# A change to a kernel

A Trainium2 kernel in raw Bass. Each change is traced through the code before it is run; then its result is given, and at the end why.

## The inputs

From the reference program:

~~~python
D_MODEL = 1024
BATCH = 1
SEQ = 256
DEPTH = 1
ATTN_HEAD_DIM = 64
ATTN_HEADS = D_MODEL // ATTN_HEAD_DIM
ATTN_KV_HEADS = ATTN_HEADS // 4
ATTN_GROUP = ATTN_HEADS // ATTN_KV_HEADS
WINDOW = 128
MLSTM_HEADS = 8
MLSTM_V_DIM = D_MODEL // MLSTM_HEADS
MLSTM_QK_DIM = MLSTM_V_DIM // 2
MLSTM_CHUNK = 64
CONV_WIDTH = 4
GATE_SOFTCAP = 15.0
D_FF = ((8 * D_MODEL // 3 + 127) // 128) * 128
FFN_RESIDUAL_WEIGHT = 0.5
NORM_EPS = 1e-6
SZ_AQ = ATTN_HEADS * ATTN_HEAD_DIM
SZ_AK = ATTN_KV_HEADS * ATTN_HEAD_DIM
SZ_AV = ATTN_KV_HEADS * ATTN_HEAD_DIM
SZ_MQ = MLSTM_HEADS * MLSTM_QK_DIM
SZ_MK = MLSTM_HEADS * MLSTM_QK_DIM
SZ_MV = MLSTM_HEADS * MLSTM_V_DIM
SZ_MO = MLSTM_HEADS * MLSTM_V_DIM
SZ_MI = MLSTM_HEADS
SZ_MF = MLSTM_HEADS
SZ_GATES = 2 * D_MODEL
F_OFFSET = SPLIT_POINTS[7]
IN_WIDTH = SPLIT_POINTS[8] + SZ_GATES
MEM_TOKENS = 256
EPS = 1e-6
GLA_HEADS = 4
GLA_DK = 64
GLA_DV = 128
GLA_GATE_RANK = 16
GLA_GATE_NORM = 16.0
GLA_CHUNK = 64
MLA_HEADS = 8
MLA_V = 64
def setup_inputs(seed=0):
    out = dict(first_inputs(seed))
    for name, value in second_inputs(seed + 1).items():
        if name != "x":
            out[name + "_2"] = value
    return out
def setup_inputs(seed=0):
    import zlib
    import numpy as np
    out = dict(_drawn_inputs(seed))
    spreads = {}
    factors = {'attn_sinks': 7.427,
     'mlstm_head_norm': 2.941,
     'norm_mix_2': 3.087,
     'gla_gate_b_2': 2.87,
     'gla_out_norm_2': 7.546,
     'mla_q_a_norm_2': 8.0,
     'mla_kv_a_norm_2': 8.0,
     'mla_q_norm_2': 8.0,
     'mla_k_norm_2': 8.0,
     'norm_xa_2': 8.0,
     'norm_mem_2': 8.0,
     'xa_q_norm_2': 8.0,
     'xa_k_norm_2': 8.0,
     'norm_ffn_2': 13.47,
     'ffn_conv_b_2': 18.749}
    for name, (base, spread) in spreads.items():
        noise = np.random.default_rng([zlib.crc32(name.encode()), seed]).standard_normal(out[name].shape)
        drawn = base * np.exp(spread * noise) if base else spread * noise
        out[name] = __import__('jax').numpy.asarray(drawn.astype(out[name].dtype))
    for name, factor in factors.items():
        out[name] = (out[name] * factor).astype(out[name].dtype)
    return out
~~~

## The kernel

This version passes the check below. Parts that the changes do not touch are left out, as marked.

~~~python
import numpy as np
import concourse.bass as bass
from concourse import mybir
from contextlib import ExitStack
P = 128
T = 256
TB = T // P
D = 1024
DC = D // P
FF = 2816
FC = FF // P
FP = FC // 2
# ... lines 13 to 15 left out
EPS = 1e-6
NEG = -1.0e30
C_ID, C_ONE = 0, 128
# ... lines 19 to 31 left out
STAGES = [("f1u", 22, 22), ("f1d", 8, 4), ("wq", 4, 4), ("wkv", 2, 2), ("wmqk", 4, 4), ("wmv", 4, 4),
          ("wmo", 4, 4), ("wg", 8, 8), ("pa", 4, 4), ("pm", 4, 4), ("wo", 4, 4), ("f2u", 22, 22), ("f2d", 8, 4),
          ("w2", 2, 2), ("ukv", 1, 0), ("uq", 1, 4), ("gg", 6, 6), ("xk", 2, 2),
# ... lines 35 to 41 left out
def shared_signals():
    kinds = [
        ("norm", ("hi", "lo"), (4, 4), [(f"n{k}", 1) for k in (1, 2, 3, 5, 6, 8)]),
        ("norm", ("sq", "ps", "ss"), (4, 3, 1), [(f"n{k}", 1) for k in (2, 3, 5, 6, 8)]),
        ("norm", ("sd", "rs"), (1, 1), [(f"n{k}", 1) for k in (1, 2, 3, 5, 8)]),
        ("norm", ("rc", "sp"), (1, 1), [(f"n{k}", 1) for k in (1, 2, 5)]),
        ("norm", ("hs",), (1,), [(f"n{k}", 1) for k in (3, 8)]),
        ("softmax", ("mx", "ex", "sc", "tp", "pt", "pv", "yo"), (4, 4, 1, 1, 1, 1, 1), [("at", 8), ("ml", 4), ("xa", 2)]),
        ("ff", ("hh", "hl", "si", "sr"), (1, 1, 1, 1), [("f1u", FP), ("f2u", FP), ("f3u", FP)]),
    ]
    found = {}
    for kind, signals, each, stages in kinds:
        for sig, n in zip(signals, each):
            base = 0
            for st, units in stages:
                found[f"{st}_{sig}"] = (f"{kind}_{sig}", base)
                base += n * units
    chains = {
        "mixer2_dve": [("e7", 1), ("mem_lo", 4), ("kpe", 1), ("la_lo", 1), ("rho2", 1), ("kv_e", 1), ("kv_rd", 1), ("akv", 1),
                       ("rho7", 1), ("k_ss", 4), ("k_ms", 1), ("gl_zr", 1), ("eq", 1), ("kt", 1), ("qt", 1), ("gl_cum", 2),
                       ("gl_d", 1), ("q_ss", 4), ("q_ms", 1), ("gl_am", 2), ("gl_S", 3), ("gl_ss", 2), ("gl_ms", 1),
                       ("gl_y", 2), ("e6", 1), ("xq_y", 2), ("xf_ms", 1)],
# ... lines 64 to 70 stand in the diff
    for sem, order in chains.items():
        base = 0
        for sig, n in order:
            found[sig] = (sem, base)
            base += n
    return found
SHARED = shared_signals()
WIDE = ("n3", "n8")
MIX = 20
def shape_constants():
    c = np.zeros((P, C_ALL), np.float32)
    i = np.arange(P)
    c[i, C_ID + i] = 1
    c[:, C_ONE:C_ONE + P] = 1
    q, k = i[:, None], i[None, :]
    c[:, C_PREV:C_PREV + P] = np.where(k > q, 0, NEG)
    c[:, C_OWN:C_OWN + P] = np.where(k <= q, 0, NEG)
    c[:, C_OWN2:C_OWN2 + P] = np.where(k <= q, 0, NEG)
    c[:, C_RESET:C_RESET + T] = np.arange(T) % 64 != 0
    c[:, C_GLA:C_GLA + P] = (q // 64 == k // 64) & (q <= k)
    for h in range(8):
        c[:, C_HOT + h * 8 + h] = 1
    c[:, C_INV:C_INV + 16] = np.float32(10000.0) ** (-np.arange(16).astype(np.float32) / np.float32(16))
    c[:, C_EPS] = EPS
    return c
def build(nc, A, consts, out):
    f32, f32r, i32 = mybir.dt.float32, mybir.dt.float32r, mybir.dt.int32
    ALU, ACT = mybir.AluOpType, mybir.ActivationFunctionType
    MUL, ADD, SUB, MAX, MIN = ALU.mult, ALU.add, ALU.subtract, ALU.max, ALU.min
    SLAB0, ACC0, SLABS = first_numbers()
    ctx = ExitStack()
    with ctx:
# ... lines 103 to 105 left out
        def S(name):
            name = SHARED.get(name, (name, 0))[0]
            if name not in sems:
                sems[name] = ctx.enter_context(nc.semaphore("s_" + name))
            return sems[name]
        def signal(name, count):
            return S(name), SHARED.get(name, (name, 0))[1] + count
# ... lines 113 to 118 left out
        xn = sb("xn", [P, DC, T])
# ... lines 120 to 139 left out
        vv = sb("vv", [P, 4])
# ... lines 141 to 236 left out
                cqh = sb("cqh", [P, 3, T], f32r, scope=s1)
# ... lines 238 to 263 left out
        Q = [ctx.enter_context(nc.psum_tensor(f"part{i}", [P, 512], f32)) for i in range(6)]
        ident = cst[:, C_ID:C_ID + P]
        ones = cst[:, C_ONE:C_ONE + P]
# ... lines 267 to 279 left out
        w0 = xn
# ... lines 281 to 285 left out
        ytok = xn[:, :, :].rearrange("p c t -> p (c t)").rearrange("p (b f) -> p b f", b=TB)
        xtok = ytok
        qsq = xn[:, :, :].rearrange("p (j c) t -> p j (c t)", c=2)
# ... lines 289 to 303 left out
        def acc_freed(eng, n, i=0):
            eng.wait_ge(*signal(f"acc_free{n % 2}", n // 2 + 1 + i))
# ... lines 306 to 322 left out
        EXTRA = {SLAB0["w2"]: "pe", SLAB0["uq"]: "uq", SLAB0["ukv"]: "ukv"}
# ... lines 324 to 328 left out
        def parts(kind, t, slot):
# ... lines 330 to 336 left out
            if kind == "uq":
                return [(w[:, 0:768], r[:, 0:768]), (w[:, 768:1536], r[:, 768:1536])]
            return [(w[:, 0:512], r[:, 0:512]), (w[:, 512:1024], r[:, 512:1024])]
        def split_hi(act, s, i=0, only=None):
            if s >= SLABS:
                return
            loaded(act, s, i)
            if s == VALUES:
                act.wait_ge(*signal("gates_in", 16))
            slot = s % 2
            if s in EXTRA:
                slab_used(act, s - 2)
                todo = parts(EXTRA[s], wh, slot)
                for n, (d, r) in enumerate(todo):
                    ins = nc.scalar.activation(d, r, ACT.Copy)
                ins.then_inc(S("w_hi"), 2)
                return
            nk, nw = shape_of(s)
            for half, (a, b) in enumerate(halves(nk)):
                if only is not None and half != only:
                    continue
                if s >= 2:
                    slab_used(act, s - 2, i, half if shape_of(s - 2) == (nk, nw) and s - 2 not in EXTRA else 1)
                nc.scalar.activation(wh[:, slot, a * nw:b * nw], raw[:, slot, a * nw:b * nw],
                                     ACT.Copy).then_inc(S("w_hi"), 1)
        def split_lo(dve, s, i=0, only=None):
            if s >= SLABS:
                return
            slot = s % 2
            if s in EXTRA:
                dve.wait_ge(*signal("w_hi", 2 * s + 2))
                for (d, r), (h, _) in zip(parts(EXTRA[s], wl, slot), parts(EXTRA[s], wh, slot)):
                    ins = nc.vector.tensor_tensor(d, r, f(h), SUB)
                ins.then_inc(S("w_lo"), 2)
                return
            nk, nw = shape_of(s)
            for half, (a, b) in enumerate(halves(nk)):
                if only is not None and half != only:
                    continue
                dve.wait_ge(*signal("w_hi", 2 * s + half + 1 + 4 * i))
                nc.vector.tensor_tensor(wl[:, slot, a * nw:b * nw], raw[:, slot, a * nw:b * nw],
                                        f(wh[:, slot, a * nw:b * nw]), SUB).then_inc(S("w_lo"), 1)
        block = ctx.enter_context(nc.Block())
        @block.sync
        def _(sp):
# ... lines 382 to 392 left out
            def load(s, i, src, kind=None):
# ... lines 394 to 398 left out
                elif kind == "uq":
                    d = raw[:, s % 2, 0:1536].rearrange("p (k c) -> p k c", k=2)
                elif kind == "ukv":
# ... lines 402 to 498 left out
            s0 = SLAB0["w2"]
# ... lines 500 to 502 left out
            load(SLAB0["uq"], 0, A["mla_w_uq_2"][0].rearrange("(k p) c -> p k c", p=P), "uq")
            for k, c in enumerate((J_V, J_K, J_Q, J_V + 256, J_OG, J_OG + 256)):
                load(SLAB0["gg"] + k, 0, win2[:, :, c:c + 256])
            kv = A["xa_w_kv_2"][0].rearrange("(k p) c -> p k c", p=P)
            many("xk", kv, 0)
            many("wo2", A["w_out_2"][0].rearrange("(k p) c -> p k c", p=P), 0)
            many("xq", A["xa_w_q_2"][0].rearrange("(k p) c -> p k c", p=P), 0)
            many("xv", kv, 512)
            xow = A["xa_w_o_2"][0].rearrange("(k p) c -> p k c", p=P)
            for k in range(2):
                load(SLAB0["xo"] + k, 0, xow[:, :, k * 512:(k + 1) * 512])
            feed_forward("f3u", "f3d", A["ffn_w_gate_2"][0], A["ffn_w_up_2"][0], A["ffn_w_down_2"][0])
            rows_out = out[0].rearrange("(b p) c -> p b c", p=P)
            for q in range(3):
                c = slice(q * 256, (q + 1) * 256)
                acc_freed(sp, ACC0["f3d"] + q)
                sp.dma_start(rows_out[:, :, c], xtok[:, :, c]).then_inc(S("stored"), 16)
            for b in range(TB):
                sp.wait_ge(*signal("res", b + 1))
                sp.dma_start(rows_out[:, b, 768:D], xtok[:, b, 768:D]).then_inc(S("stored"), 16)
            sp.wait_ge(*signal("stored", 16 * 5))
        @block.tensor
        def _(pe):
            mm = nc.tensor.matmul
            def normed_input(st):
# ... lines 528 to 544 stand in the diff
            def norm_spread(st):
                pe.wait_ge(*signal(st + "_rc", 1))
                last = 4 if st == "n5" else 2
                for n in range(last):
                    ins = mm(Q[0][:, n * P:(n + 1) * P], rcol[:, n:n + 1].broadcast_to([P, P]), ident,
                             start=n == 0, stop=n == last - 1, skip_group_check=True)
                ins.then_inc(S(st + "_sp"), 1)
            def rows_of_x():
                acc_freed(pe, ACC0["xo"] + 2)
                acc_freed(pe, ACC0["xo"] + 3)
                for b in range(TB):
                    for g in range(2):
                        for c in range(4):
                            ins = nc.tensor.transpose(Q[1 + 2 * b + g][:, c * P:(c + 1) * P],
                                                      xT[:, 4 * g + c, b * P:(b + 1) * P], ident)
                        ins.then_inc(S("res_ps"), 1)
            def two_transposes(bank):
                if bank is Q[4]:
                    pe.wait_ge(*signal("g1_ok", 1))
                nc.tensor.transpose(bank[:, 0:124], ident[0:124, :], ident[0:124, 0:124])
                nc.tensor.transpose(bank[:, P:P + 120], ident[0:120, :], ident[0:120, 0:120])
            def late(st):
                if st == "n8":
                    return lambda k: k == 6 and (rows_of_x(), norm_spread(st))
                return lambda k: k == 6 and norm_spread(st)
            def open_acc(n, i=0):
                if n >= 2:
                    acc_freed(pe, n - 2, i)
            def product(s, i, nk, n, xh, xl, k0=0, first=True, last=True, tokens=False,
                        before=None, width=P, part=None, used=(1, 1), nw=256, c0=0):
                o, slot = L[n % 2], s % 2
                for half, (ka, kb) in enumerate(halves(nk)):
# ... lines 577 to 579 left out
                    for k in range(ka, kb):
                        if before is not None:
                            before(k)
                        for m in range(2):
# ... lines 584 to 596 left out
                            for q, (a, b) in enumerate(three):
                                ins = mm(dst, a, b, start=st and q == 0, stop=en_ and q == 2, skip_group_check=True)
                    if used[half]:
                        ins.then_inc(S("w_used"), used[half])
            def opening(name, st, xh, xl, extra=None):
# ... lines 602 to 604 left out
                if st == "n1":
                    product(s + 1, 0, 8, n + 1, xh, xl, before=lambda k: (k == 4 and norm_spread(st), k == 6 and two_transposes(Q[4])))
# ... lines 607 to 623 left out
            def last_columns(s, n):
                banks = (L[n % 2], Q[5])
                for r in range(2):
                    slot = (s + r) % 2
                    for half, (ka, kb) in enumerate(halves(11)):
# ... lines 629 to 632 left out
                        for k, m in order:
                            c, t = slice(k * 256, (k + 1) * 256), slice(m * P, (m + 1) * P)
                            xa, xb = hh[:, 11 * r + k, t], hl[:, 11 * r + k, t]
                            for q, (a, b) in enumerate(((xa, wh[:, slot, c]), (xb, wh[:, slot, c]), (xa, wl[:, slot, c]))):
                                ins = mm(banks[m][:, 0:T], a, b, start=r + k + q == 0, stop=r == 1 and k == 10 and q == 2,
                                         skip_group_check=True)
# ... lines 639 to 664 left out
            def attention(st, units, scores, prob, probT, values, outputs):
                def do_scores(u):
                    if u >= 1:
                        pe.wait_ge(*signal(st + "_mx", 4 * u))
                    for hh_ in range(4):
                        q, k = scores(u, hh_)
                        w = k.shape[1]
                        ins = mm(Q[hh_ % 2][:, (hh_ // 2) * 256:(hh_ // 2) * 256 + w], q, k,
                                 start=True, stop=True, skip_group_check=True)
# ... lines 674 to 683 left out
                def do_outputs(u):
# ... lines 685 to 688 left out
                    for lo, hi, o0, hs in outputs:
                        for b in range(units[u]):
# ... lines 691 to 693 left out
                            ins = mm(bank[lo:hi, o0:o0 + P * len(hs)], v, x, start=b == 0 and o0 == 0,
                                     stop=b == units[u] - 1, skip_group_check=True)
# ... lines 696 to 700 left out
            def turning(n):
                for _ in range(n):
                    mm(Q[0][:, 0:P], ident, ident, start=True, stop=True, skip_group_check=True)
# ... lines 704 to 736 left out
            for half, (ka, kb) in enumerate(halves(8)):
                lo_ready(pe, VALUES, 0, half)
                for k in range(ka, kb):
                    c = slice(k * GW, (k + 1) * GW)
                    for m in range(2):
                        t = slice(m * P, (m + 1) * P)
                        mm(banks[m][:, 0:GW], ah[:, k, t], wh[:, slot, c], start=k == 0, stop=False, skip_group_check=True)
                        mm(banks[m][:, 0:GW], al[:, k, t], wh[:, slot, c], start=False, stop=False, skip_group_check=True)
                        ins = mm(banks[m][:, 0:GW], ah[:, k, t], wl[:, slot, c], start=False, stop=k == 7, skip_group_check=True)
                ins.then_inc(S("w_used"), 1)
            def gate_rows():
                acc_freed(pe, ACC0["wkv"] + 1)
# ... lines 749 to 769 left out
            def m_scores(h):
                p0 = 64 * (h % 2)
                bank = Q[h % 6]
                for b in range(TB):
                    ks = qk[p0:p0 + 64, 4 + h // 2, b * P:(b + 1) * P]
                    qs = qk[p0:p0 + 64, h // 2, b * P:T]
                    ins = mm(bank[:, b * 256:b * 256 + T - b * P], ks, qs, start=b == 0, stop=True, skip_group_check=True)
# ... lines 777 to 788 left out
            def m_numerators(g):
# ... lines 790 to 792 left out
                for n, h in enumerate(M_HEADS[g]):
                    first, second = numer(g, 0)[:, n, :], numer(g, 1)[:, n, :]
                    mm(first, w0[:, h, 0:P], mv[:, 0, h, :], start=n == 0, stop=True, skip_group_check=True)
                    mm(second, w0[:, h, P:T], mv[:, 0, h, :], start=n == 0, stop=False, skip_group_check=True)
                    ins = mm(second, w1[:, h, :], mv[:, 1, h, :], start=False, stop=True, skip_group_check=True)
# ... lines 798 to 839 left out
            def memory_in(q, r):
                if (q, r) == (0, 1):
                    pe.wait_ge(*signal("mem_in", 16))
                    transpose_in(memraw, "mem_ps", Q[2:6])
            feed_forward("f2u", "f2d", "n3", between=memory_in)
            def key_sums():
                pe.wait_ge(*signal("la_sq", 1))
                for b in range(TB):
                    mm(Q[1][:, b:b + 1], sq[:, 2, b * P:(b + 1) * P], ones[:, 0:1], start=b == 0, stop=True,
                       skip_group_check=True)
                pe.wait_ge(*signal("kpe", 1))
                for b in range(TB):
                    ins = nc.tensor.transpose(Q[1][:, 64 + 32 * b:96 + 32 * b], kr[32:64, b * P:(b + 1) * P],
                                              cst[32:64, C_ID + 32:C_ID + 64])
                ins.then_inc(S("kv_ps"), 1)
            def query_sums():
                pe.wait_ge(*signal("kv_rd", 1))
                acc_freed(pe, ACC0["w2"] + 1)
                for c in range(2):
                    for b in range(TB):
                        ins = mm(Q[1][:, 2 + b:3 + b], sq[:, 3, c * T + b * P:c * T + (b + 1) * P], ones[:, 0:1],
                                 start=c + b == 0, stop=c == 1, skip_group_check=True)
                ins.then_inc(S("qs_ps"), 1)
            def gate_logits():
                acc_freed(pe, ACC0["w2"])
                for c in range(2):
                    ins = mm(Q[0][:, c * T:(c + 1) * T], w2g[0:16, c * P:(c + 1) * P], alr,
                             start=c == 0, stop=True, skip_group_check=True)
                ins.then_inc(S("gl_z"), 1)
# ... lines 869 to 883 stand in the diff
            lo_ready(pe, s, 0, 1)
            for j in range(4):
                t, w = slice((j % 2) * P, (j % 2 + 1) * P), slice((j // 2) * 512, (j // 2 + 1) * 512)
                mm(Q[2 + j][:, :], cqh[:, 2, t], wh[:, s % 2, w], start=True, stop=False)
                mm(Q[2 + j][:, :], cql[:, 2, t], wh[:, s % 2, w], start=False, stop=False)
                ins = mm(Q[2 + j][:, :], cqh[:, 2, t], wl[:, s % 2, w], start=False, stop=True)
                if j < 3:
                    ins.then_inc(S("uk_ps"), 1)
# ... lines 892 to 901 stand in the diff
                    w = slice(k * 768 + (j // 2) * 384, k * 768 + (j // 2 + 1) * 384)
                    mm(dst, cqh[:, k, t], wh[:, s % 2, w], start=k == 0, stop=False)
                    mm(dst, cql[:, k, t], wh[:, s % 2, w], start=False, stop=False)
                    ins = mm(dst, cqh[:, k, t], wl[:, s % 2, w], start=False, stop=k == 1)
                if j < 3:
                    ins.then_inc(S("uq_ps"), 1)
                else:
                    ins.then_inc(S("w_used"), 2)
            HEAD_BANKS = (Q[0], Q[1], Q[4], Q[5], Q[2], Q[3], Q[4], Q[5])
            def head_transposes(i):
                b, g = i // 2 % 2, i // 4
                if i >= 6:
                    pe.wait_ge(*signal("kq_in", i - 3))
                for h in range(4):
                    c = (4 * g + h) * 96
                    ins = nc.tensor.transpose(HEAD_BANKS[i][0:96, h * P:(h + 1) * P], (qt if i % 2 else kt)[:, b, c:c + 96], ident)
                ins.then_inc(S("kq_T"), 1)
            def ml_scores(u):
                g, blk = u // 2, u % 2
                pe.wait_ge(*signal("kq_in", 8 if g else 2 + 2 * blk))
                if u >= 1:
                    pe.wait_ge(*signal("ml_pt", u))
                for h in range(4):
                    ins = mm(Q[h % 2][:, (h // 2) * 256:(h // 2) * 256 + (blk + 1) * P],
                             qh[0:96, 4 * g + h, blk * P:(blk + 1) * P], kh[0:96, 4 * g + h, 0:(blk + 1) * P],
                             start=True, stop=True, skip_group_check=True)
# ... lines 928 to 934 left out
            def ml_outputs(u):
# ... lines 936 to 938 left out
                for h in range(4):
                    c = (4 * g + h) * 64
                    for b in range(blk + 1):
                        ins = mm(Q[4][:, h * 64:(h + 1) * 64], probT2[:, b, h * P:(h + 1) * P], vm[:, b, c:c + 64],
                                 start=h + b == 0, stop=b == blk, skip_group_check=True)
                ins.then_inc(S("ml_pv"), 1)
            def gl_scores():
                acc_freed(pe, ACC0["gg"] + 1)
# ... lines 947 to 951 left out
                acc_freed(pe, ACC0["gg"] + 2)
                for c in range(2):
                    for b in range(TB):
                        for e in range(2):
                            p0 = 64 * e
                            t = slice(b * P, (b + 1) * P)
                            ins = mm(Q[2 + e][:, c * 256 + b * P:c * 256 + (b + 1) * P], ki[p0:p0 + 64, c, t], qd[p0:p0 + 64, c, t],
                                     start=c == 0 and b == 0, stop=True, skip_group_check=True)
                ins.then_inc(S("gl_att"), 1)
            def gl_increment(k):
                if k == 0:
                    pe.wait_ge(*signal("gl_ketok", 1))
                    acc_freed(pe, ACC0["gg"])
                    acc_freed(pe, ACC0["gg"] + 3)
# ... lines 966 to 969 left out
                for c in range(2):
                    ins = mm(bank[:, c * 256:(c + 1) * 256], ketok[p0:p0 + 64, k // 2, c * P:(c + 1) * P],
                             gv[p0:p0 + 64, k // 2, c * 256:(c + 1) * 256], start=c == 0, stop=True, skip_group_check=True)
                ins.then_inc(S("gl_dS"), 1)
            def gl_outputs():
                pe.wait_ge(*signal("gl_S", 3))
                for e in range(2):
                    bank, p0 = (Q[5], Q[2])[e], 64 * e
                    for b in range(TB):
                        for c in range(2):
                            o, h = b * 256 + c * P, 2 * c + e
                            mm(bank[:, o:o + P], att[:, e, c * 256 + b * P:c * 256 + (b + 1) * P], gv[:, b, h * P:(h + 1) * P],
                               start=b + c == 0, stop=False, skip_group_check=True)
                    for k in range(1, 4):
                        r0 = 64 * (k % 2)
                        for c in range(2):
                            o = k // 2 * 256 + c * P
                            ins = mm(bank[r0:r0 + 64, o:o + P], qd[p0:p0 + 64, c, k * 64:(k + 1) * 64],
                                     stt_[p0:p0 + 64, k - 1, c, :], start=False, stop=True, skip_group_check=True)
# ... lines 989 to 1060 left out
            def xq_sums(r):
                acc_freed(pe, ACC0["xq"] + r)
                if r == 0:
                    pe.wait_ge(*signal("e6", 1))
                for c in range(2):
                    for b in range(TB):
                        h = 2 * r + c
                        ins = mm(Q[1][:, b * 4 + h:b * 4 + h + 1], sq[:, 2 + r, c * T + b * P:c * T + (b + 1) * P], ones[:, 0:1],
                                 start=r + c + b == 0, stop=True, skip_group_check=True)
                ins.then_inc(S("xq_ss"), 1)
            def xa_scores(u):
# ... lines 1072 to 1074 left out
                for h in range(4):
                    ins = mm(Q[2 + 2 * u + h // 2][:, (h % 2) * 256:(h % 2 + 1) * 256], xqt[:, h, u * P:(u + 1) * P], xkf[:, h, :],
                             start=True, stop=True, skip_group_check=True)
# ... lines 1078 to 1084 left out
            def xa_outputs(u, pair):
                pe.wait_ge(*signal("xa_pt", u + 1))
                acc_freed(pe, ACC0["xv"] + pair)
                for c in range(2):
                    h = 2 * pair + c
                    for b in range(TB):
                        ins = mm(Q[pair][:, u * 256 + c * P:u * 256 + (c + 1) * P], (probT2, probT3)[u][:, b, h * P:(h + 1) * P],
                                 xv[:, b, h * P:(h + 1) * P], start=u + c + b == 0, stop=b == 1, skip_group_check=True)
# ... lines 1093 to 1129 left out
        def _(act):
            A_ = nc.scalar.activation
            def norm_part(st, g, ready, j, src=xT, xh=ah):
# ... lines 1133 to 1137 left out
                if st == "n5":
                    for c in (2 * j, 2 * j + 1):
                        ins = A_(xn[:, c, :], src[:, c, :], ACT.Square, scale=col(V_FIN32 + c))
# ... lines 1141 to 1150 left out
            def norm_root(st):
                if st == "n5":
                    act.wait_ge(*signal("n5_v", 1))
                    A_(root[:, 0:4], vv[:, 0:4], ACT.Sqrt).then_inc(S(st + "_sd"), 1)
                elif st in WIDE:
                    act.wait_ge(*signal(st + "_ss", 1))
                    A_(std[:, 0:T], Q[0][:, 0:T], ACT.Sqrt, bias=eps).then_inc(S(st + "_sd"), 1)
                else:
                    act.wait_ge(*signal(st + "_ss", 1))
                    A_(root[:, 0:2], Q[0][:, T:T + 2], ACT.Sqrt, bias=eps).then_inc(S(st + "_sd"), 1)
            def from_accs(name):
                n = ACC0[name]
                return lambda e, j: acc_freed(e, n + j)
            def stage_loop(name, nslabs, evac, st=None):
                s, n = SLAB0[name], ACC0[name]
                def body(i, last):
                    for r in range(2):
# ... lines 1168 to 1171 left out
                        if st is not None and isinstance(i, int) and i == 0 and r == 1:
                            norm_root(st)
# ... lines 1174 to 1177 left out
            def feed_forward(up, down, st, conv=False, part=None, between=None):
                s, n = SLAB0[up], ACC0[up]
                def body(i, last):
# ... lines 1181 to 1184 left out
                    if isinstance(i, int) and i == 0 and st != "n1":
                        norm_root(st)
# ... lines 1187 to 1189 left out
                    else:
                        acc_freed(act, n, i)
# ... lines 1192 to 1196 left out
                    acc_freed(act, n + 1, i)
# ... lines 1198 to 1237 left out
            A_(root[:, 2:4], ones[:, 0:2], ACT.Sqrt).then_inc(S("roots"), 1)
# ... lines 1239 to 1252 left out
            for b in range(TB):
                if b:
                    act.wait_ge(*signal("x_sq", b))
                A_(stmp[:, :, :].rearrange("p a t -> p (a t)"), xraw[:, b, :], ACT.Square, scale=1.0 / 32,
                   accum_out=vv[:, b:b + 1]).then_inc(S("x_sq"), 1)
# ... lines 1258 to 1260 left out
            A_(root[:, 0:2], vv[:, 0:2], ACT.Sqrt, bias=vv[:, 2:3]).then_inc(S("n1_sd"), 1)
# ... lines 1262 to 1275 left out
            def with_gains(e, j):
                acc_freed(e, ACC0["f1d"] + j)
# ... lines 1278 to 1281 left out
            def sigmoid(m):
                name, v, dst, k = ("wmo", V_BMO, sigo, m - 8) if m < 12 else ("wg", V_BG, gate, m - 12)
                acc_freed(act, ACC0[name] + k)
# ... lines 1285 to 1302 left out
            for m in range(MIX):
# ... lines 1304 to 1322 left out
                elif m == 8:
                    act.wait_ge(*signal("m_colr", 1))
                    A_(ecol[:, :, :], cols[:, 1, :, :], ACT.Exp).then_inc(S("m_en"), 1)
                elif m == 16:
# ... lines 1327 to 1330 left out
                elif m == 17:
# ... lines 1332 to 1334 left out
                elif m == 19:
# ... lines 1336 to 1345 left out
            for j in range(4):
                act.wait_ge(*signal("mo_y", j + 1))
                A_(pairs(bh, j), pairs(xn, j), ACT.Copy).then_inc(S("mo_hi"), 1)
# ... lines 1349 to 1352 left out
                act.wait_ge(*signal("mg", k + 1))
                A_(pairs(ch, k), mgs[:, :], ACT.Copy).then_inc(S("mg_hi"), 1)
            updating("wo", lambda j: norm_part("n3", V_FFN2, from_accs("wo"), j))
            def memory_hi(q):
                if q == 0:
                    act.wait_ge(*signal("mem_in", 16))
                    for b in range(TB):
                        if b:
                            act.wait_ge(*signal("mem_sq", b))
                        A_(stmp[:, :, :].rearrange("p a t -> p (a t)"), memraw[:, b, :], ACT.Square, scale=1.0 / 32,
                           accum_out=ms7[:, b:b + 1]).then_inc(S("mem_sq"), 1)
                elif q < 3:
                    for j in (2 * q - 2, 2 * q - 1):
                        act.wait_ge(*signal("mem_ps", j + 1))
                        for c in range(2):
                            ins = A_(mo[:, 2 * j + c, :], Q[2 + j][:, c * T:(c + 1) * T], ACT.Copy, scale=col(V_MEM + 2 * j + c))
                        ins.then_inc(S("mem_hi"), 1)
            feed_forward("f2u", "f2d", "n3", part=lambda j: norm_part("n5", V_MIX2, from_accs("f2d"), j), between=memory_hi)
            s, n = SLAB0["w2"], ACC0["w2"]
            split_hi(act, s + 1)
            slab_used(act, s)
            A_(cqh[:, 2, :], L[n % 2][:, 0:T], ACT.Copy, scale=col(V_KVA))
# ... lines 1375 to 1395 stand in the diff
                else:
                    slab_used(act, SLAB0["ukv"])
                A_(sq[:, j // 2, j % 2 * 256:j % 2 * 256 + 256].rearrange("p (h e) -> p h e", h=4), by_head(Q[2 + j][:, :], 4)[:, :, 0:64],
                   ACT.Square).then_inc(S("k_sq"), 1)
            def query_squares(j):
                if j < 3:
                    act.wait_ge(*signal("uq_ps", j + 1))
                else:
                    slab_used(act, SLAB0["uq"])
                A_(qsq[:, j, 0:384], L[(ACC0["uq"] + j) % 2][:, 0:384], ACT.Square).then_inc(S("q_sq"), 1)
            def values_in(j):
                b, g = j % 2, j // 2
                A_(by_head(vm[:, b, g * 256:(g + 1) * 256], 4), by_head(Q[2 + j][:, :], 4)[:, :, 64:P], ACT.Copy,
                   scale=akv[:, b:b + 1]).then_inc(S("vm"), 1)
            def heads_in(i):
                b, g = i // 2 % 2, i // 4
                act.wait_ge(*signal("kq_T", i + 1))
                bank = (Q[0], Q[1], Q[4], Q[5], Q[2], Q[3], Q[4], Q[5])[i]
                x = by_head(bank[0:96, :], 4)
                if i % 2:
                    ins = A_(qh[0:96, 4 * g:4 * g + 4, b * P:(b + 1) * P], x, ACT.Copy)
                else:
# ... lines 1418 to 1492 left out
            acc_freed(act, ACC0["gg"] + 4)
# ... lines 1494 to 1501 left out
            def xk_squares(r):
                acc_freed(act, ACC0["xk"] + r)
# ... lines 1504 to 1590 left out
        def _(dve):
            V = nc.vector
            steps = [0]
            def link(ins, n=1):
                ins.then_inc(S("dve_step"), 1)
                steps[0] += 1
                dve.wait_ge(*signal("dve_step", steps[0]))
# ... lines 1598 to 1640 left out
            def feed_forward(up, down, st, conv=False, low=None, between=None):
                s, n = SLAB0[up], ACC0[up]
                def body(i, last):
# ... lines 1644 to 1654 left out
                    if conv:
                        for j in range(3):
                            for m in range(2):
                                w = vec[:, bass.ds(V_FCW + j * FC + m + i * 2, 1)]
                                o, x = gcv[:, m * T:(m + 1) * T], gpad[:, m, j:j + T]
                                if j == 0:
                                    if m == 0:
                                        acc_freed(dve, n, i)
# ... lines 1663 to 1669 left out
                    elif not isinstance(i, int) or i > 0:
# ... lines 1671 to 1726 left out
            def attention(st, units, prob, scale, mask, yout, sink=None):
# ... lines 1728 to 1741 left out
                def divide(u):
                    w = units[u] * P
                    dve.wait_ge(*signal(st + "_ex", 4 * u + 4))
                    if sink:
                        dve.wait_ge(*signal(st + "_se", u + 1))
                        link(V.tensor_tensor(rsm[:, u % 2, :], rsm[:, u % 2, :], rs2[:, u % 2, :], ADD))
                    link(V.reciprocal(rin[:, u % 2, :], rsm[:, u % 2, :]))
# ... lines 1749 to 1755 left out
            V.memset(vv[:, 2:3], EPS).then_inc(S("first_eps"), 1)
# ... lines 1757 to 1771 left out
            def narrow_inputs(q):
# ... lines 1773 to 1776 left out
                link(V.tensor_copy(vec[:, P:P + VEC1], Q[4][:, P:P + VEC1]))
                V.tensor_scalar(vec[:, V_FIN32:V_FIN32 + 8], vec[:, V_FINAL:V_FINAL + 8], 1.0 / 32, None, MUL).then_inc(S("gains"), 1)
                link(V.tensor_tensor(vec[:, V_MIX2:V_MIX2 + 8], vec[:, V_MIX2:V_MIX2 + 8], vec[:, V_FINAL:V_FINAL + 8], MUL))
# ... lines 1780 to 1790 left out
                link(V.tensor_copy(posf[:, :], posi[:, :]))
                link(V.tensor_tensor(ang[:, :, :], across(posf[:, :], 16),
                                     cst[:, C_INV:C_INV + 16].rearrange("p (a c) -> p a c", a=1).broadcast_to([P, TB, 16]), MUL))
                link(V.tensor_scalar(turn[:, :, :], ang[:, :, :], float(1 / TWO_PI), MAGIC, MUL, ADD))
                link(V.tensor_scalar(turn[:, :, :], turn[:, :, :], MAGIC, None, SUB))
                for c in (c1, c2, c3):
                    link(V.scalar_tensor_tensor(ang[:, :, :], turn[:, :, :], -c, ang[:, :, :], MUL, ADD))
                link(V.tensor_scalar(quarter[:, :, :], ang[:, :, :], float(np.pi / 2), None, ADD))
                link(V.tensor_scalar(tmpr[:, :, :], quarter[:, :, :], float(np.pi), TWO_PI, ALU.is_gt, MUL))
                link(V.tensor_tensor(quarter[:, :, :], quarter[:, :, :], tmpr[:, :, :], SUB))
# ... lines 1801 to 1806 left out
            def with_bias(name, dst, v):
                def evac(i, r):
                    k = 2 * i + r
                    scaled_out(name, k, dst(k))
                    acc_freed(dve, ACC0[name] + k)
# ... lines 1812 to 1827 left out
            acc_freed(dve, n)
# ... lines 1829 to 1874 left out
            def m_gates():
                dve.wait_ge(*signal("m_e", 2))
                link(V.tensor_tensor_scan(Gc[:, :], cst[0:8, C_ONE:C_ONE + 1].broadcast_to([8, T]), lse[:, :], 0.0, MUL, ADD))
# ... lines 1878 to 1888 left out
            def m_sums(g):
# ... lines 1890 to 1897 left out
                link(ins)
                for b in range(TB):
                    ins = V.tensor_tensor(dcol[:, b, heads], dcol[:, b, heads], numer(g, b)[:, :, P], MAX)
                link(ins)
# ... lines 1902 to 1904 left out
                link(ins)
            def m_normed():
                dve.wait_ge(*signal("m_sd", 1))
                link(V.reciprocal(ssm[:, :, :], ssm[:, :, :]))
# ... lines 1909 to 1914 left out
            def m_gated():
                for j in range(4):
                    dve.wait_ge(*signal("mo_T", j + 1))
                    for c in range(2):
                        h = 2 * j + c
                        ins = V.scalar_tensor_tensor(xn[:, h, :], Q[j][:, c * T:(c + 1) * T], col(V_HEAD + h), sigo[:, h, :], MUL, MUL)
                    ins.then_inc(S("mo_y"), 1)
            s_mix = SLAB0["wmqk"]
            for m in range(MIX):
# ... lines 1924 to 1935 left out
                elif m < 8:
# ... lines 1937 to 1942 left out
                elif m == 6:
# ... lines 1944 to 1946 left out
                elif 8 <= m < 16:
                    conv(m - 8)
                elif m == 17:
                    for h in range(6):
                        m_weighted(h)
                elif m == 18:
# ... lines 1953 to 1955 left out
                elif m == 19:
# ... lines 1957 to 1964 left out
            link(V.scalar_tensor_tensor(dcol[:, :, :], dcol[:, :, :], P * EPS, dcol[:, :, :], MUL, MUL))
# ... lines 1966 to 1973 left out
            lows("mo", xn, bh, bl, 4)
# ... lines 1975 to 1977 left out
            acc_freed(dve, ACC0["pa"] + 2)
            acc_freed(dve, ACC0["pa"] + 3)
            for k in range(4):
                s, n = SLAB0["pm"] + k, ACC0["pm"] + k
                split_lo(dve, s + 1)
                slab_used(dve, s)
                V.tensor_tensor(mgb[:, :], L[n % 2][:, :], pairs(gate, 4 + k), MUL).then_inc(free_sem(n), 1)
                acc_freed(dve, n)
                V.tensor_tensor(mgs[:, :], mgb[:, :], pairs(gate, k), ADD).then_inc(S("mg"), 1)
                dve.wait_ge(*signal("mg_hi", k + 1))
                V.tensor_tensor(pairs(cl, k), mgs[:, :], f(pairs(ch, k)), SUB).then_inc(S("mg_lo"), 1)
            updating("wo", add_to_x("wo", SLAB0["wo"], ACC0["wo"]), lambda j: norm_low("n3", V_FFN2, j))
            def memory_lo(q):
                if q == 0:
                    dve.wait_ge(*signal("mem_sq", 2))
                    V.tensor_scalar(e7[:, :], ms7[:, 0:2], EPS, EPS, ADD, MUL).then_inc(S("e7"), 1)
                elif q < 3:
                    for j in (2 * q - 2, 2 * q - 1):
                        dve.wait_ge(*signal("mem_hi", j + 1))
                        for c in range(2):
                            k = 2 * j + c
                            ins = V.scalar_tensor_tensor(mlo[:, k, :], Q[2 + j][:, c * T:(c + 1) * T], col(V_MEM + k), f(mo[:, k, :]), MUL, SUB)
                        ins.then_inc(S("mem_lo"), 1)
# ... lines 2001 to 2020 stand in the diff
                            gk32[:, :].rearrange("p (a e) -> p a e", a=1).broadcast_to([P, TB, 32]), MUL).then_inc(S("kv_rd"), 1)
            dve.wait_ge(*signal("kv_rd", 1))
            dve.wait_ge(*signal("kv_e", 1))
            dve.wait_ge(*signal("rho2", 1))
            dve.wait_ge(*signal("sines", 1))
            V.reciprocal(a2[:, :], e2[:, :])
            V.tensor_tensor(pen[:, :], pe2[:, :], rho2[:, :], MUL)
            V.tensor_tensor(ktmp[:, :, 0:16], kpt[:, :, 16:32], sinT[:, :, 0:16], MUL)
            link(V.tensor_tensor(ktmp[:, :, 16:32], kpt[:, :, 0:16], sinT[:, :, 16:32], MUL))
            link(V.tensor_tensor(kpt[:, :, :], kpt[:, :, :], cosT[:, :, :], MUL))
            link(V.tensor_tensor(kpt[:, :, :], kpt[:, :, :], ktmp[:, :, :], ADD))
            dve.wait_ge(*signal("n5_sp", 1))
            V.tensor_copy(rstd[:, 0:T], Q[0][:, 0:T]).then_inc(S("n5_rs"), 1)
            V.tensor_copy(std[:, 0:T], Q[0][:, T:512])
            dve.wait_ge(*signal("n5_rs", 1))
            V.tensor_tensor(alr, L[n % 2][0:16, T:512], rstd[0:16, 0:T], MUL).then_inc(free_sem(n), 1)
            dve.wait_ge(*signal("kv_sd", 1))
# ... lines 2038 to 2049 stand in the diff
                dve.wait_ge(*signal("k_sq", j + 1))
                sums(ssk[:, j % 2, j // 2 * 4:j // 2 * 4 + 4], sq[:, j // 2, j % 2 * 256:j % 2 * 256 + 256], 4).then_inc(S("k_ss"), 1)
            dve.wait_ge(*signal("k_ss", 4))
            for b in range(TB):
                ins = V.tensor_scalar(ssk[:, b, :], ssk[:, b, :], a2[:, b:b + 1], pen[:, b:b + 1], MUL, ADD)
            ins.then_inc(S("k_ms"), 1)
            dve.wait_ge(*signal("gl_z", 1))
            for c in range(2):
                ins = V.tensor_scalar(zg[:, c * T:(c + 1) * T], Q[0][:, c * T:(c + 1) * T], col(V_GATEB + c), None, ADD)
            ins.then_inc(S("gl_zr"), 1)
            def query_in(j):
                b, g, n = j % 2, j // 2, ACC0["uq"] + j
                dve.wait_ge(*signal("q_sq", j + 1))
                V.tensor_tensor(by_head(qt[:, b, g * 384:(g + 1) * 384], 4), by_head(L[n % 2][:, 0:384], 4),
                                gq96[:, :].rearrange("p (a e) -> p a e", a=1).broadcast_to([P, 4, 96]), MUL).then_inc(free_sem(n), 1)
            g0, n0 = SLAB0["gg"], ACC0["gg"]
            query_in(0)
            split_lo(dve, g0, only=0)
            query_in(1)
            split_lo(dve, g0, only=1)
            query_in(2)
            dve.wait_ge(*signal("qs_ps", 1))
            link(V.scalar_tensor_tensor(eq[:, :], vv[:, 0:2], EPS, Q[1][:, 2:4], MUL, ADD))
            V.tensor_scalar(eq[:, :], eq[:, :], 96 * EPS, None, MUL).then_inc(S("eq"), 1)
            query_in(3)
            dve.wait_ge(*signal("k_sd", 1))
            link(V.reciprocal(rk[:, :, :], rk[:, :, :]))
# ... lines 2077 to 2079 left out
            link(ins)
# ... lines 2081 to 2088 left out
            acc_freed(dve, ACC0["uq"] + 2)
            acc_freed(dve, ACC0["uq"] + 3)
# ... lines 2091 to 2095 left out
            link(V.tensor_tensor(tr[:, :, :, 16:32], q8[:, :, :, 64:80], by_token(sinT, 16, 32), MUL))
            link(V.tensor_tensor(q8[:, :, :, 64:96], q8[:, :, :, 64:96], by_token(cosT, 0, 32), MUL))
# ... lines 2098 to 2100 left out
            link(V.scalar_tensor_tensor(zg[:, :], zg[:, :], 0.0, lg[:, :], MIN, SUB))
# ... lines 2102 to 2117 left out
            link(V.reciprocal(nF[:, :, :], nF[:, :, :]))
            link(V.tensor_scalar(nF[:, :, :], nF[:, :, :], -1.0, None, MUL))
# ... lines 2120 to 2130 left out
            def ml_leave(u):
                g, blk = u // 2, u % 2
                dve.wait_ge(*signal("ml_ex", 4 * u + 4))
                link(V.reciprocal(rin[:, u % 2, :], rsm[:, u % 2, :]))
# ... lines 2135 to 2173 left out
            def gl_gated():
                dve.wait_ge(*signal("gl_sd", 1))
                dve.wait_ge(*signal("sog", 1))
                link(V.reciprocal(grs[:, :, :], grs[:, :, :]))
# ... lines 2178 to 2184 left out
            def xk_sums(r):
                dve.wait_ge(*signal("xk_sq", r + 1))
                link(sums(xss[:, r, :], sq[:, 2 + r, :], 4))
                V.scalar_tensor_tensor(xss[:, r, :].rearrange("p (b h) -> p b h", b=TB), xss[:, r, :].rearrange("p (b h) -> p b h", b=TB),
                                       1.0 / P, across(e7[:, :], 2), MUL, ADD).then_inc(S("xk_ms"), 1)
            def xk_scaled(r):
                dve.wait_ge(*signal("xk_sd", r + 1))
                link(V.reciprocal(rxk[:, r, :], rxk[:, r, :]))
# ... lines 2193 to 2271 left out
            def xa_leave(pair):
                if pair == 0:
                    dve.wait_ge(*signal("xa_ex", 8))
                    link(V.reciprocal(rin[:, :, :], rsm[:, :, :]))
# ... lines 2276 to 2283 left out
            V.tensor_scalar(e6[:, :], Q[0][:, T:T + 2], EPS, P * EPS, ADD, MUL).then_inc(S("e6"), 1)
# ... lines 2285 to 2293 left out
            link(V.reciprocal(nF3[:, :, :], nF3[:, :, :]))
            link(V.tensor_scalar(nF3[:, :, :], nF3[:, :, :], -1.0, None, MUL))
# ... lines 2296 to 2324 left out
        def _(pool):
            G = nc.gpsimd
            def norm_pairs(st):
                for j in range(1, 4):
# ... lines 2329 to 2332 left out
                    if st == "n5":
                        if j > 1:
                            pool.wait_ge(*signal("n5_ps2", j - 1))
                        G.tensor_tensor(pairs(xn, 0), pairs(xn, 0), pairs(xn, j), ADD).then_inc(S("n5_ps2"), 1)
# ... lines 2337 to 2349 left out
            def m_exponents(part):
                if part == 0:
                    pool.wait_ge(*signal("rows_in", 16))
                    pool.wait_ge(*signal("m_colr", 1))
                    acc_freed(pool, ACC0["wmv"] + 3)
# ... lines 2355 to 2376 left out
            norm_pairs("n5")
            pool.wait_ge(*signal("n5_ss", 1))
# ... lines 2379 to 2402 left out
~~~

## The check

Each version is built for the chip and then run in the instruction-level simulator with its race detector on. The run must end, and the outputs must be finite and agree with the reference within bounds. A version can fail by a data race, a semaphore race, a deadlock, NaN or inf, wrong values, a read of memory that it has not written, or a refusal by the build. The simulator fills memory that was never written with NaN and refuses most reads of bytes that still belong to an earlier tile. The race detector takes semaphore waits and drains, with what follows from them, as order. Queue order serves between TensorE's matmuls and transposes, except in the row-tile case below; on another engine it does not order a compute instruction's write after an earlier compute instruction's read, whatever the distance. It also counts as data races, when nothing orders them, two engines on one PSUM bank and 32-partition quadrant, reads included; two matmuls from different row tiles of one tiling mode into one bank and quadrant; and two Pool instructions in which different Q7 cores both read or both write the same 16 partitions, the cores being counted from each operand's start partition. A wait on an engine's compute instruction covers its earlier compute instructions. Most reads of SBUF or PSUM bytes last written under another tensor's name are refused, padding included.

## Change 1, to the kernel above

~~~diff
--- before.py
+++ after.py
@@ -64,7 +64,7 @@
         "mixer2_act": [("mem_sq", 2), ("mem_hi", 4), ("la_sq", 1), ("mem_sd", 1), ("kpe_sq", 1), ("kv_sd", 1), ("lq_sq", 1),
                        ("k_sq", 4), ("q_sq", 4), ("k_sd", 1), ("gl_l", 3), ("q_sd", 1), ("gl_e", 3), ("gl_ketok", 1),
                        ("sog", 1), ("gl_sq", 2), ("gl_sd", 1), ("xf_sd", 1)],
-        "mixer2_pe": [("mem_ps", 4), ("kv_ps", 1), ("uk_ps", 3), ("gl_z", 1), ("qs_ps", 1), ("uq_ps", 3), ("kq_T", 8),
+        "mixer2_pe": [("mem_ps", 4), ("kv_ps", 1), ("uk_ps", 3), ("gl_z", 1), ("uq_ps", 3), ("kq_T", 8),
                       ("gl_keT", 1), ("gl_att", 1), ("gl_dS", 3), ("gl_o", 2), ("go_T", 2), ("lo_T", 2), ("xq_ss", 2),
                       ("xo_T", 2)],
     }
@@ -528,17 +528,20 @@
                 return lambda k: k % 2 == 0 and pe.wait_ge(*signal(st + "_lo", k // 2 + 1))
             def norm_sums(st):
                 pe.wait_ge(*signal(st + "_ps", 3))
-                if st == "n5":
-                    pe.wait_ge(*signal("n5_ps2", 3))
                 for c in range(2):
                     for b in range(TB):
                         t = slice(c * T + b * P, c * T + (b + 1) * P)
                         ins = mm(Q[0][:, T + b:T + b + 1], sq[:, 0, t], ones[:, 0:1],
                                  start=c + b == 0, stop=c == 1, skip_group_check=True)
-                        if st == "n5":
-                            ins = mm(Q[0][:, T + 2 + b:T + 3 + b], xn[:, c, b * P:(b + 1) * P], ones[:, 0:1],
-                                     start=False, stop=c == 1, skip_group_check=True)
-                ins.then_inc(S(st + "_ss"), 1)
+                if st != "n5":
+                    ins.then_inc(S(st + "_ss"), 1)
+            def gained_sums():
+                pe.wait_ge(*signal("n5_ps2", 3))
+                for c in range(2):
+                    for b in range(TB):
+                        ins = mm(Q[0][:, T + 2 + b:T + 3 + b], xn[:, c, b * P:(b + 1) * P], ones[:, 0:1],
+                                 start=False, stop=c == 1, skip_group_check=True)
+                ins.then_inc(S("n5_ss"), 1)
             def norm_everywhere(st):
                 pe.wait_ge(*signal(st + "_hs", 1))
                 mm(Q[0][:, 0:T], ones, sq[:, 0, 0:T], start=True, stop=True).then_inc(S(st + "_ss"), 1)
@@ -869,15 +872,16 @@
             def latent_hook(k):
                 if k == 1:
                     norm_sums("n5")
-                elif k == 4:
+                elif k == 3:
                     key_sums()
-                elif k == 6:
-                    norm_spread("n5")
+                elif k == 5:
+                    gained_sums()
             s, n = SLAB0["w2"], ACC0["w2"]
             open_acc(n)
             product(s, 0, 8, n, ah, al, before=normed_input("n5"), width=64)
             open_acc(n + 1)
             product(s + 1, 0, 8, n + 1, ah, al, before=latent_hook)
+            norm_spread("n5")
             s = SLAB0["ukv"]
             pe.wait_ge(*signal("la_lo", 1))
             pe.wait_ge(*signal("mem_lo", 4))
@@ -892,10 +896,11 @@
                 else:
                     ins.then_inc(S("w_used"), 2)
             gate_logits()
-            query_sums()
             s, n = SLAB0["uq"], ACC0["uq"]
             lo_ready(pe, s, 0, 1)
             for j in range(4):
+                if j == 2:
+                    query_sums()
                 open_acc(n + j)
                 t, dst = slice((j % 2) * P, (j % 2 + 1) * P), L[(n + j) % 2][:, 0:384]
                 for k in range(2):
@@ -1375,21 +1380,21 @@
             act.wait_ge(*signal("n5_ps", 3))
             A_(sq[:, 2, 0:T], L[n % 2][:, 0:T], ACT.Square, scale=P ** -0.5).then_inc(S("la_sq"), 1)
             split_hi(act, s + 2)
-            norm_root("n5")
             act.wait_ge(*signal("mem_sq", 2))
             A_(ms7[:, 2:4], ms7[:, 0:2], ACT.Sqrt, bias=eps).then_inc(S("mem_sd"), 1)
             act.wait_ge(*signal("kv_ps", 1))
             for b in range(TB):
                 ins = A_(ktmp[:, b, :], Q[1][:, 64 + 32 * b:96 + 32 * b], ACT.Square, accum_out=pe2[:, b:b + 1])
             ins.then_inc(S("kpe_sq"), 1)
+            norm_root("n5")
             act.wait_ge(*signal("kv_e", 1))
             A_(rt2[:, :], e2[:, :], ACT.Sqrt).then_inc(S("kv_sd"), 1)
+            split_hi(act, SLAB0["uq"])
             slab_used(act, s + 1)
             n += 1
             for c in range(2):
                 A_(cqh[:, c, :], L[n % 2][:, c * T:(c + 1) * T], ACT.Copy, scale=col(V_QA + c))
             A_(sq[:, 3, :], L[n % 2][:, :], ACT.Square, scale=1.0 / 16).then_inc(S("lq_sq"), 1)
-            split_hi(act, SLAB0["uq"])
             def key_squares(j):
                 if j < 3:
                     act.wait_ge(*signal("uk_ps", j + 1))
@@ -2001,20 +2006,20 @@
             feed_forward("f2u", "f2d", "n3", low=lambda j: norm_low("n5", V_MIX2, j), between=memory_lo)
             s, n = SLAB0["w2"], ACC0["w2"]
             split_lo(dve, s + 1)
-            dve.wait_ge(*signal("n5_ss", 1))
-            link(V.tensor_scalar(vv[:, 2:4], Q[0][:, T:T + 2], EPS, None, ADD))
-            V.scalar_tensor_tensor(vv[:, 0:2], vv[:, 2:4], EPS, Q[0][:, T + 2:T + 4], MUL, ADD).then_inc(S("n5_v"), 1)
             slab_used(dve, s)
             dve.wait_ge(*signal("la_sq", 1))
             V.tensor_copy(kr[32:64, :], L[n % 2][32:64, T:512]).then_inc(S("kpe"), 1)
             V.scalar_tensor_tensor(cql[:, 2, :], L[n % 2][:, 0:T], col(V_KVA), f(cqh[:, 2, :]), MUL, SUB).then_inc(S("la_lo"), 1)
+            split_lo(dve, s + 2)
+            dve.wait_ge(*signal("n5_ss", 1))
+            link(V.tensor_scalar(vv[:, 2:4], Q[0][:, T:T + 2], EPS, None, ADD))
+            V.scalar_tensor_tensor(vv[:, 0:2], vv[:, 2:4], EPS, Q[0][:, T + 2:T + 4], MUL, ADD).then_inc(S("n5_v"), 1)
             dve.wait_ge(*signal("n5_sd", 1))
             V.reciprocal(rcol[:, 0:4], root[:, 0:4]).then_inc(S("n5_rc"), 1)
             dve.wait_ge(*signal("n5_v", 1))
             V.tensor_scalar(ev64[:, :], vv[:, 0:2], 64 * EPS, None, MUL)
             dve.wait_ge(*signal("n5_rc", 1))
             V.tensor_tensor(rho2[:, :], rcol[:, 0:2], rcol[:, 0:2], MUL).then_inc(S("rho2"), 1)
-            split_lo(dve, s + 2)
             dve.wait_ge(*signal("kpe_sq", 1))
             V.scalar_tensor_tensor(e2[:, :], vv[:, 0:2], EPS, Q[1][:, 0:2], MUL, ADD).then_inc(S("kv_e"), 1)
             V.tensor_tensor(kpt[:, :, :], Q[1][:, 64:128].rearrange("p (b e) -> p b e", b=TB),
@@ -2038,12 +2043,12 @@
             V.reciprocal(akv[:, :], rt2[:, :]).then_inc(S("akv"), 1)
             dve.wait_ge(*signal("mem_sd", 1))
             V.reciprocal(ms7[:, 2:4], ms7[:, 2:4]).then_inc(S("rho7"), 1)
+            split_lo(dve, SLAB0["uq"])
             dve.wait_ge(*signal("lq_sq", 1))
             n += 1
             for c in range(2):
                 ins = V.scalar_tensor_tensor(cql[:, c, :], L[n % 2][:, c * T:(c + 1) * T], col(V_QA + c), f(cqh[:, c, :]), MUL, SUB)
             ins.then_inc(free_sem(n), 1)
-            split_lo(dve, SLAB0["uq"])
             def sums(dst, src, n):
                 return V.tensor_reduce(dst, by_head(src, n), axis=mybir.AxisListType.X, op=ADD)
             for j in range(4):
~~~

### Trace

1. The diff in order:
   - `mixer2_pe` drops `("qs_ps", 1)`, so `qs_ps` becomes a semaphore of its own.
   - `norm_sums("n5")` loses its `n5_ps2` wait and its xn matmuls. A new `gained_sums` holds them (Q[0] columns T+2, T+3) and the `n5_ss` increment.
   - `latent_hook` runs key_sums at k==3 and gained_sums at k==5. `norm_spread("n5")` moves after the product.
   - `query_sums()` moves from before the uq loop to j==2 (Q[1] columns 2:4).
   - ACT: `norm_root("n5")` moves after `kpe_sq`. `split_hi(act, SLAB0["uq"])` moves ahead of the `cqh` copies.
   - DVE: the n5_ss block moves below `la_lo` and `split_lo(dve, s + 2)`.
   - DVE: `split_lo(dve, SLAB0["uq"])` moves ahead of the `cql[:, c, :]` writes.

2. Chain order: do the shared counts still match issue order?
   - PE issues kv_ps, uk_ps ×3, gl_z, uq_ps 1 and 2, the separate qs_ps, then uq_ps 3. With the entry gone, every later base falls by one together with its increments. `S` and `signal` both fall back to `(name, 0)`, so the wait `signal("qs_ps", 1)` is at 1.
   - ACT issues la_sq, mem_sd, kpe_sq, kv_sd, lq_sq, as listed. `n5_sd` lives on `norm_sd`.
   - DVE issues kpe, la_lo, rho2, kv_e, kv_rd, akv, rho7, as listed.
   - The counts close.

3. Q[0] bits. norm_sums starts the bank at c+b==0, then writes columns T and T+1 twice. gained_sums uses `start=False` on columns T+2 and T+3. The Trainium skill's PSUM page says a matmul without first_mm overwrites where the bit is clear and adds where it is set. The start cleared the whole bank, so c=0 overwrites and c=1 adds. Between the two only Q[1] (key_sums) and the L accumulator are written. The sums are right.

4. Does `n5_ss` still cover the T:T+2 columns? It is on the last gained matmul, and earlier PE matmuls are covered by it. The DVE reads of Q[0] follow it, and PE next writes Q[0] in norm_spread, after `n5_rc`. That follows `n5_sd`, which follows `n5_v`, issued on the second DVE read. No bank conflict there.

5. Is there a cycle?
   - PE at k==3 needs la_sq and kpe. DVE gives kpe after `slab_used(dve, s)` and la_sq, neither of which now waits on n5_ss.
   - k==5 needs n5_ps2, from Pool.
   - DVE's `split_lo(dve, s + 2)` needs w_hi from `split_hi(act, s + 2)`, which waits for slab s.
   - ACT passes kv_ps (k==3), then norm_root needs n5_v, which DVE gives after k==5.
   - norm_spread needs n5_rc, which follows n5_sd.
   - ACT's `split_hi` of uq waits for slab uq-2 = s+1, the end of that product.
   - No cycle in the printed lines.

6. The moved slab splits. STAGES gives w2 2 slabs and 2 accumulators, ukv 1 and 0, uq 1 and 4. So ukv is s+2, uq is s+3, and ACC0["uq"] = ACC0["w2"] + 2. `split_hi` of uq writes wh slot (s+3)%2, the slot of s+1, behind slab_used(s+1). `split_lo` of uq waits w_hi 2·uq+2, which comes later than that. The slots are safe.

7. What did the old positions order besides? The uq matmuls read `cqh[:, k, t]` and `cql[:, k, t]` for k = 0, 1. These are written by ACT in `A_(cqh[:, c, :], ...)` and by DVE in `ins = V.scalar_tensor_tensor(cql[:, c, :], ...)`, whose last carries `free_sem(n)` for accumulator w2+1. Before, two things stood in front of j=0: query_sums, with `acc_freed(pe, ACC0["w2"] + 1)`, and `lo_ready(pe, s, 0, 1)` on a split_lo issued after the cql writes. Both were moved.

8. Which waits now precede j=0 on PE?
   - `gate_logits()`: `acc_freed(pe, ACC0["w2"])`, met by the increment on the `alr` instruction. That stands before `kv_sd`, `akv`, `rho7`, the uq split_lo and the cql writes on DVE.
   - `lo_ready(pe, s, 0, 1)` for uq: its body is left out, but the increments of w_lo for uq come from split_lo, `ins.then_inc(S("w_lo"), 2)`. That now stands before `dve.wait_ge(*signal("lq_sq", 1))` and before both cql writes. That increment covers DVE's earlier work, not the `cql` writes issued after it.
   - `open_acc(n + 0)`: acc_freed(uq+0-2) = acc_freed(w2+0), again the alr increment. The w2+1 free belongs to the other parity semaphore.
   - Between `open_acc` and the matmuls the printed lines hold only `t, dst`, `for k in range(2)` and `w`.

9. Does another chain reach cqh? split_lo of uq waits w_hi, and ACT raises that in `split_hi(act, SLAB0["uq"])`, now ahead of the cqh copies. `kv_sd` and `mem_sd` are earlier still. So at j=0, k=0, `mm(dst, cqh[:, k, t], ...)` is unordered with ACT's write and `mm(dst, cql[:, k, t], ...)` with DVE's. The Trainium skill's overview says engines run in parallel and synchronize only through semaphores.

10. Trips. j=0: unordered for k=0 and k=1. j=1: `open_acc(uq+1)` waits acc_freed(w2+1), carried by the second cql write, which itself waited for lq_sq behind the cqh copies. So j=1 onward is ordered. j=2: query_sums' own waits are already met. The hole is j=0 alone.

11. Timing. After w_lo for uq, DVE still has two 256-column cql writes to issue, while PE reaches cql[:, 0] after one 384-column matmul. The overlap is real as well as formal. A possible second face is that the bytes at that moment are unwritten under `cqh`/`cql`, giving NaN or a refused read.

12. query_sums at j==2 writes Q[1] after kv_rd. DVE reads `Q[1][:, 2:4]` after qs_ps, and the e2 and kpt reads of Q[1] precede kv_rd. That is sound.

13. Weighing: the missing order between the cqh/cql writes and the j=0 uq matmuls holds on every schedule, since no semaphore path exists. The forecast is a data race in SBUF; an unwritten read is the lesser alternative.

Verdict before the run: it fails with a data race (chance of passing: 4 in 100).

### Result

The version failed with a data race.

~~~text
RaceCondition: Single-core race (core 0)
READ(cqh) without proper synchronization with prior op WRITE(cqh) which is Activation instruction #443, but this READ is only synchronized with Activation instructions through #442.
Prior Instruction I-7361 : ACT Activation wait:S[s_w_used]>=200 out=[dt.float32r@cqh_set:[[768, 128], [1, 256]]] in=[dt.float32@acc1_set:[[512, 128], [1, 256]], 0, dt.float32@vec_set+117:[[256, 128], [1, 1]], 0] func=ActivationFunctionType.Copy 
Current Instruction I-4466 :  PE Matmult wait:S[s_acc_free0]>=46 out=[dt.float32@acc0_set:[[512, 128], [1, 384]]] in=[dt.float32r@wh_set+2816:[[5632, 128], [1, 384]], dt.float32r@cqh_set:[[768, 128], [1, 128]]] start_tensor_calc=True stop_tensor_calc=False tile_size=(128, 128) tile_position=(0, 0) 
~~~

## Trying a fix

Steps 7 to 10 found it: PE I-4466, the j=0 `cqh` read, waits only for `s_acc_free0` >= 46; ACT I-7361 writes `cqh`. A repair must order both `cqh` and `cql`; w2+1's free does, keeping `query_sums` at j==2 and the early splits.

~~~diff
--- before.py
+++ after.py
@@ -899,4 +899,5 @@
             s, n = SLAB0["uq"], ACC0["uq"]
             lo_ready(pe, s, 0, 1)
+            acc_freed(pe, ACC0["w2"] + 1)
             for j in range(4):
                 if j == 2:
~~~

The free of w2+1 is raised by the last `cql` write, which follows `lq_sq` and so the `cqh` copies; all j=0 operands are then ordered. Its producers need nothing from the uq matmuls, so no cycle arises, and no count changes. Left-out lines could still have leaned on the old `n5_ss` or `query_sums` positions; that hidden second fault is the main risk, a modest one. Chance of passing: 90 in 100.

The patched version passed the check.

The run confirms that the added wait closes the race, and no second fault showed; the patched version was not run on a chip. It cures the fault and keeps the moves. It gives up starting j = 0, k = 0 before the writes for k = 1.

## Why change 1 failed

The deciding rule is in the Trainium skill's overview: engines run in parallel and synchronize only through semaphores. A chip could therefore multiply by bytes not yet written (not run). Before the change, `query_sums()` ahead of the loop protected these reads with `acc_freed(pe, ACC0["w2"] + 1)`, whose increment stands on the second `cql` write, behind `lq_sq` and so behind both `cqh` copies. The wait of `lo_ready(pe, s, 0, 1)`, as step 8 reads its left-out body, protected them too, since the uq `split_lo` then followed the `cql` writes; the change moved both protections away.

The trace in hindsight. The forecast was right. Steps 7 to 9 decided it, and they hold. The result confirms the `cqh` half; the `cql` half of step 9 is not named by the message, though the patched version orders it by the same wait. Steps 7 and 8 rest on `lo_ready`, whose body is left out, and the message agrees with their reading. Step 11's NaN or refused read did not come first, and the message reports a missing order, so it does not show that step's overlap in time; what those bytes hold stays open.

To carry over. When an increment is moved across operand writes, or a helper with its own wait is moved past the matmuls that read the operands, check which wait still orders those writes before the first matmul that reads them, not only the later trips of the loop.
